# Moving part of the Strassen operand preparation for the up-projection into the output-projection loop, with pools regrouped and the first up-projection units interleaved with the last token transposes

A Trainium2 kernel in Tile, reviewed for correctness before it was run.

## The reference

~~~python
import math
import jax, jax.numpy as jnp
from jax import lax
import numpy as np
D_MODEL = 1024
BATCH = 1
SEQ = 1024
DEPTH = 1
DEC_BATCH = 8
DEC_SEQ = 16
PAST_LEN = 1024
CHUNK = 64
N_PAST_CHUNKS = 8
BAND = (N_PAST_CHUNKS + 1) * CHUNK
HEAD_DIM = 64
ATT_W = D_MODEL // 2
N_HEADS = ATT_W // HEAD_DIM
CONV_CH = D_MODEL - ATT_W
N_CONV_GROUPS = CONV_CH // HEAD_DIM
MIX_W = ATT_W + CONV_CH
PROJ_W = 3 * ATT_W + 3 * CONV_CH
CONV_W = 3
REL_CLIP = 128
D_FF = ((8 * D_MODEL // 3 + 127) // 128) * 128
EPS = 1e-6
NEG_INF = -1e30
SCALE = HEAD_DIM ** -0.5
kernel_name = "hybrid_streaming_encoder_step"
def rmsnorm(x, g):
    xf = x.astype(jnp.float32)
    y = xf * lax.rsqrt(jnp.mean(xf * xf, axis=-1, keepdims=True) + EPS)
    return (y * g.astype(jnp.float32)).astype(x.dtype)
def group_rmsnorm(x, g, groups):
    shp = x.shape
    xf = x.astype(jnp.float32).reshape(shp[:-1] + (groups, shp[-1] // groups))
    y = xf * lax.rsqrt(jnp.mean(xf * xf, axis=-1, keepdims=True) + EPS)
    return (y.reshape(shp) * g.astype(jnp.float32)).astype(x.dtype)
def causal_dwconv(u_ext, w):
    T = u_ext.shape[1] - (CONV_W - 1)
    out = w[0] * u_ext[:, 0:T]
    for i in range(1, CONV_W):
        out = out + w[i] * u_ext[:, i:i + T]
    return out
def rel_bias(table, q_off, k_off):
    idx = jnp.clip(q_off[:, None] - k_off[None, :], -REL_CLIP, REL_CLIP) + REL_CLIP
    return table[:, idx]
def band_softmax(qc, kb, vb, bias, mask):
    s = jnp.einsum('bcqhd,bckhd->bchqk', qc, kb).astype(jnp.float32) + bias.astype(jnp.float32)
    s = jnp.where(mask[None, :, None, None, :], s, NEG_INF)
    p = jax.nn.softmax(s, axis=-1).astype(vb.dtype)
    return jnp.einsum('bchqk,bckhd->bcqhd', p, vb)
def chunk_band_attention(q, k, v, table):
    Bn, T, H, Dh = q.shape
    nc = T // CHUNK
    qc = (q * SCALE).reshape(Bn, nc, CHUNK, H, Dh)
    pad = jnp.zeros((Bn, N_PAST_CHUNKS, CHUNK, H, Dh), k.dtype)
    def band(t):
        tp = jnp.concatenate([pad, t.reshape(Bn, nc, CHUNK, H, Dh)], axis=1)
        return jnp.concatenate([tp[:, s:s + nc] for s in range(N_PAST_CHUNKS + 1)], axis=2)
    kb, vb = band(k), band(v)
    k_off = jnp.arange(BAND) - N_PAST_CHUNKS * CHUNK
    bias = rel_bias(table, jnp.arange(CHUNK), k_off)
    slot_ok = (jnp.arange(nc)[:, None] + jnp.arange(N_PAST_CHUNKS + 1)[None, :]) >= N_PAST_CHUNKS
    mask = jnp.repeat(slot_ok, CHUNK, axis=1)
    out = band_softmax(qc, kb, vb, bias, mask)
    return out.reshape(Bn, T, H * Dh)
def cached_band_attention(q, k, v, table, ck, cv):
    Bn, Tn, H, Dh = q.shape
    Lc = ck.shape[1]
    kb = jnp.concatenate([ck, k], axis=1)[:, None]
    vb = jnp.concatenate([cv, v], axis=1)[:, None]
    k_off = jnp.arange(Lc + Tn) - Lc
    bias = rel_bias(table, jnp.arange(Tn), k_off)
    mask = jnp.ones((1, Lc + Tn), dtype=bool)
    out = band_softmax((q * SCALE)[:, None], kb, vb, bias, mask)
    return out.reshape(Bn, Tn, H * Dh)
def trunk_layer(x, attn_fn, conv_hist, ffn_hist, ln1, w_in, rel_table, conv_w, attn_g, conv_g,
                w_out, ln2, w_up, fconv_w, fconv_b, w_down):
    Bn, T, _ = x.shape
    h = rmsnorm(x, ln1)
    proj = h @ w_in
    q = proj[..., 0:ATT_W].reshape(Bn, T, N_HEADS, HEAD_DIM)
    k = proj[..., ATT_W:2 * ATT_W].reshape(Bn, T, N_HEADS, HEAD_DIM)
    v = proj[..., 2 * ATT_W:3 * ATT_W].reshape(Bn, T, N_HEADS, HEAD_DIM)
    o = 3 * ATT_W
    bg = proj[..., o:o + CONV_CH]
    cg = proj[..., o + CONV_CH:o + 2 * CONV_CH]
    hv = proj[..., o + 2 * CONV_CH:o + 3 * CONV_CH]
    att = attn_fn(q, k, v, rel_table)
    u_ext = jnp.concatenate([conv_hist, cg * hv], axis=1)
    z = bg * causal_dwconv(u_ext, conv_w)
    mixed = jnp.concatenate([group_rmsnorm(att, attn_g, N_HEADS),
                             group_rmsnorm(z, conv_g, N_CONV_GROUPS)], axis=-1) @ w_out
    x = x + mixed
    up = rmsnorm(x, ln2) @ w_up
    up_ext = jnp.concatenate([ffn_hist, up], axis=1)
    a = causal_dwconv(up_ext, fconv_w) + fconv_b
    x = x + (jax.nn.silu(a[..., :D_FF]) * a[..., D_FF:]) @ w_down
    return x, k, v, u_ext[:, -(CONV_W - 1):], up_ext[:, -(CONV_W - 1):]
def setup_inputs(seed: int = 0) -> dict:
    key = jax.random.key(seed)
    ks = jax.random.split(key, 24)
    f32 = jnp.float32
    att_cache = min(N_PAST_CHUNKS * CHUNK, PAST_LEN)
    n = lambda i, shape, s: jax.random.normal(ks[i], shape, f32) * s
    return {
        "x_prompt": n(0, (BATCH, SEQ, D_MODEL), 1.0),
        "x_sample": n(1, (DEC_BATCH, DEC_SEQ, D_MODEL), 1.0),
        "cache_attn_k": n(2, (DEPTH, DEC_BATCH, att_cache, N_HEADS, HEAD_DIM), 1.0),
        "cache_attn_v": n(3, (DEPTH, DEC_BATCH, att_cache, N_HEADS, HEAD_DIM), 1.0),
        "state_mix_conv": n(4, (DEPTH, DEC_BATCH, CONV_W - 1, CONV_CH), 1.0),
        "state_ffn_conv": n(5, (DEPTH, DEC_BATCH, CONV_W - 1, 2 * D_FF), 1.0),
        "ln1": 1.0 + n(6, (DEPTH, D_MODEL), 0.02),
        "w_in": n(7, (DEPTH, D_MODEL, PROJ_W), D_MODEL ** -0.5),
        "rel_table": n(8, (DEPTH, N_HEADS, 2 * REL_CLIP + 1), 0.2),
        "conv_w": n(9, (DEPTH, CONV_W, CONV_CH), CONV_W ** -0.5),
        "attn_g": 1.0 + n(10, (DEPTH, ATT_W), 0.02),
        "conv_g": 1.0 + n(11, (DEPTH, CONV_CH), 0.02),
        "w_out": n(12, (DEPTH, MIX_W, D_MODEL), MIX_W ** -0.5),
        "ln2": 1.0 + n(13, (DEPTH, D_MODEL), 0.02),
        "w_up": n(14, (DEPTH, D_MODEL, 2 * D_FF), D_MODEL ** -0.5),
        "fconv_w": n(15, (DEPTH, CONV_W, 2 * D_FF), CONV_W ** -0.5),
        "fconv_b": n(16, (DEPTH, 2 * D_FF), 0.01),
        "w_down": n(17, (DEPTH, D_FF, D_MODEL), D_FF ** -0.5),
        "final_norm": 1.0 + n(18, (D_MODEL,), 0.02),
    }
def reference(x_prompt, x_sample, cache_attn_k, cache_attn_v, state_mix_conv, state_ffn_conv,
              ln1, w_in, rel_table, conv_w, attn_g, conv_g, w_out, ln2, w_up, fconv_w, fconv_b,
              w_down, final_norm):
    Bp, Tp, _ = x_prompt.shape
    keep = min(N_PAST_CHUNKS * CHUNK, Tp)
    xp, xs = x_prompt, x_sample
    kp_l, vp_l, cp_l, fp_l = [], [], [], []
    ks_l, vs_l, cs_l, fs_l = [], [], [], []
    for l in range(DEPTH):
        w = (ln1[l], w_in[l], rel_table[l], conv_w[l], attn_g[l], conv_g[l], w_out[l],
             ln2[l], w_up[l], fconv_w[l], fconv_b[l], w_down[l])
        zc = jnp.zeros((Bp, CONV_W - 1, CONV_CH), xp.dtype)
        zf = jnp.zeros((Bp, CONV_W - 1, 2 * D_FF), xp.dtype)
        xp, kp, vp, cp, fp = trunk_layer(xp, chunk_band_attention, zc, zf, *w)
        kp_l.append(kp[:, Tp - keep:])
        vp_l.append(vp[:, Tp - keep:])
        cp_l.append(cp)
        fp_l.append(fp)
        ck, cv = cache_attn_k[l], cache_attn_v[l]
        samp_attn = lambda q, k, v, t, ck=ck, cv=cv: cached_band_attention(q, k, v, t, ck, cv)
        xs, kk, vv, cs, fs = trunk_layer(xs, samp_attn, state_mix_conv[l], state_ffn_conv[l], *w)
        ks_l.append(kk)
        vs_l.append(vv)
        cs_l.append(cs)
        fs_l.append(fs)
    y_prompt = rmsnorm(xp, final_norm)
    y_sample = rmsnorm(xs, final_norm)
    return (y_prompt, y_sample,
            jnp.stack(kp_l), jnp.stack(vp_l), jnp.stack(cp_l), jnp.stack(fp_l),
            jnp.stack(ks_l), jnp.stack(vs_l), jnp.stack(cs_l), jnp.stack(fs_l))
_first_inputs = setup_inputs
def setup_inputs(seed=0):
    import zlib
    import numpy as np
    out = dict(_first_inputs(seed))
    spreads = {}
    factors = {'attn_g': 4.968, 'conv_g': 5.15, 'ln2': 2.724, 'fconv_b': 8.0, 'final_norm': 2.885}
    for name, (base, spread) in spreads.items():
        noise = np.random.default_rng([zlib.crc32(name.encode()), seed]).standard_normal(out[name].shape)
        drawn = base * np.exp(spread * noise) if base else spread * noise
        out[name] = __import__('jax').numpy.asarray(drawn.astype(out[name].dtype))
    for name, factor in factors.items():
        out[name] = (out[name] * factor).astype(out[name].dtype)
    return out
_narrow_inputs = setup_inputs
def setup_inputs(seed=0):
    out = dict(_narrow_inputs(seed))
    wider = {'attn_g': 3.6, 'conv_g': 3.6, 'ln2': 3.03, 'final_norm': 3.25}
    for name, times in wider.items():
        mean = out[name].mean()
        out[name] = (mean + times * (out[name] - mean)).astype(out[name].dtype)
    return out
_drawn_inputs = setup_inputs
def setup_inputs(seed=0):
    import zlib
    import numpy as np
    out = dict(_drawn_inputs(seed))
    spreads = {}
    factors = {}
    for name, (base, spread) in spreads.items():
        noise = np.random.default_rng([zlib.crc32(name.encode()), seed]).standard_normal(out[name].shape)
        drawn = base * np.exp(spread * noise) if base else spread * noise
        out[name] = __import__('jax').numpy.asarray(drawn.astype(out[name].dtype))
    for name, factor in factors.items():
        out[name] = (out[name] * factor).astype(out[name].dtype)
    return out
~~~

## The kernel before

This version passed the check below.

Parts that the change does not touch are left out, as marked.

~~~python
from collections import deque
from contextlib import ExitStack
import numpy as np
import concourse.bass as bass
import concourse.tile as tile
from concourse import mybir
from concourse._compat import with_exitstack
F32 = mybir.dt.float32
R32 = mybir.dt.float32r
AF = mybir.ActivationFunctionType
ALU = mybir.AluOpType
P = 128
D = 1024
KT = 8
NB = 3
GT = 288
BT = 384
TOK = 1152
SEQ = 1024
NS = 8
TS = 16
NF = 22
PAIRS = 4
PAST = 512
NK = PAST + TS
EXT = 2 + SEQ + NS * (TS + 2)
CV = EXT - 2
EPS = 1e-6
NEG = -1e30
HT = TOK // 2
CH = HT // 2
NT = TOK // P
NCONV = 2
C_ID, C_ONE, C_IND, C_SM, C_SC, C_END = 0, 128, 129, 193, 197, 198
SFILL = (2, 1, 2, 1, 2, 1, 2, 1)
def PLAN(v, qk, mx):
    return [(v, 0, 9, 4), (qk, 1, 6, 14), (v, 1, 9, 22), (qk, 2, 6, 30), (mx, 0, 9, 40), (qk, 3, 6, 46), (mx, 1, 9, 62)]
def ext_parts(t, b):
    if b < 2:
        return [((0, BT), t[:, 2 + b * BT : 2 + (b + 1) * BT])]
    smp = t[:, 2 + SEQ :].rearrange("p (s w) -> p s w", w=TS + 2)
    return [((0, 256), t[:, 2 + 768 : 2 + SEQ]), ((256, 384), smp[:, :, 2 : TS + 2])]
def conv_parts(t, b):
    if b < 2:
        return [((0, BT), t[:, b * BT : (b + 1) * BT])]
    smp = t[:, 2 + SEQ : 2 + SEQ + NS * (TS + 2)].rearrange("p (s w) -> p s w", w=TS + 2)
# ... lines 47 to 52 left out
def body(ctx: ExitStack, tc: tile.TileContext, A: dict):
    nc = tc.nc
    PSUM = bass.MemoryType.PSUM
    act, vec, pool, pe, sync = nc.scalar, nc.vector, nc.gpsimd, nc.tensor, nc.sync
    cp = ctx.enter_context(tc.tile_pool(name="cp", bufs=1))
    dp = ctx.enter_context(tc.tile_pool(name="dp", bufs=1, space=bass.MemoryType.DRAM))
    early = ctx.enter_context(ExitStack())
    wp = early.enter_context(tc.tile_pool(name="wp", bufs=2))
    hp = early.enter_context(tc.tile_pool(name="hp", bufs=5))
    spst = ctx.enter_context(ExitStack())
    pa = spst.enter_context(tc.tile_pool(name="pa", bufs=4, space=PSUM))
    x2d = [dp.tile([P, D], F32, name=f"x2d{t}", tag=f"x2d{t}") for t in range(NT)]
    xnd = [dp.tile([P, 4, TOK], F32, name=f"xnd{n}", tag=f"xnd{n}") for n in range(2)]
    md = [dp.tile([P, TOK], F32, name=f"md{f}", tag=f"md{f}") for f in range(NF)]
    cst = cp.tile([P, C_END], F32, name="cst")
    vecs = cp.tile([P, 16], F32, name="vecs")
    cw = cp.tile([P, 4, 3], F32, name="cw")
    chist = cp.tile([P, 4, NS, 2], F32, name="chist")
    cpst = cp.tile([P, 4, 2], F32, name="cpst")
    RT = cp.tile([P, 9], F32, name="RT")
    ident = cst[:, C_ID : C_ID + P]
    selc = cst[:, C_SC : C_SC + 1]
    allone = cp.tile([P, 32], F32, name="allone")
# ... lines 76 to 79 left out
    def bank(name):
        return pa.tile([P, 512], F32, tag="a", name=name)
    def load_w(src, wh=None, wl=None, then=None):
        wr = wp.tile([P, 1024], F32, tag="wr", name="wr")
        if wh is None:
            wh = wp.tile([P, 1024], R32, tag="wh", name="wh")
            wl = wp.tile([P, 1024], R32, tag="wl", name="wl")
        for c in (slice(0, 512), slice(512, 1024)) if then else (slice(0, 1024),):
            sync.dma_start(wr[:, c], src[:, c])
            if then and c.start == 0:
                then()
            act.activation(wh[:, c], wr[:, c], AF.Copy)
            vec.tensor_tensor(wl[:, c], wr[:, c], wh[:, c].bitcast(F32), ALU.subtract)
        return wh, wl
    def mm3(ps, lh, ll, rh, rl, start, stop):
        pe.matmul(ps, lh, rh, start=start, stop=False)
        pe.matmul(ps, lh, rl, start=False, stop=False)
        pe.matmul(ps, ll, rh, start=False, stop=stop)
    def wide_mm3(ps, lh, ll, wh, wl, start, stop):
        for l, w, x, y in ((lh, wh, start, False), (lh, wl, False, False), (ll, wh, False, stop)):
            for n in range(2):
                pe.matmul(ps[n], l, w[:, 512 * n : 512 * n + 512], start=x, stop=y)
    def unit(w, H, L, b, ks=range(KT), ps=None):
        wh, wl = w
        ps = bank("pu")[:, :BT] if ps is None else ps
        for k in ks:
            c = slice(k * P, (k + 1) * P)
            bs = slice(b * BT, (b + 1) * BT)
            mm3(ps, wh[:, c], wl[:, c], H(k)[:, bs], L(k)[:, bs], k == 0, k == KT - 1)
        return ps
    def rsqrt(tp, ve, out=None, npart=P, tag="h", width=BT, bufs=3):
        r = tp.tile([P, width], F32, tag=tag, name="rsr", bufs=bufs)[:npart, : ve.shape[1]]
        t = tp.tile([P, width], F32, tag=tag, name="rst", bufs=bufs)[:npart, : ve.shape[1]]
# ... lines 113 to 119 left out
    def rstd_of(tp, rows, weight, rt, bank):
# ... lines 121 to 124 left out
        ve = tp.tile([P, 9], F32, tag="rv", name="ve", bufs=3)[:, :n]
        vec.tensor_scalar(ve, ps[:, :n], EPS, None, ALU.add)
        rsqrt(tp, ve, rt, tag="rv", width=9, bufs=3)
        yield
        per = 3 if n == 9 else n
        for lo in range(0, n, per):
            ps = bank("rb")
            for t in range(lo, lo + per):
                d = tp.tile([P, P], F32, tag="s", name="rd", bufs=4)
                vec.tensor_scalar(d, ident, 0.0, rt[:, t : t + 1], ALU.mult, ALU.add)
                pe.matmul(ps[:, (t - lo) * P : (t - lo + 1) * P], d, ident, start=True, stop=True)
            yield lo // per, ps[:, : per * P]
    def block_rstd(tp, part, sq, rt, bank):
        st = bank("st")
        n = part.shape[1]
        for k in range(KT):
            c = slice(32 * (k % 4), 32 * (k % 4) + 32)
            pe.matmul(st[c, :n], allone, sq(k), start=k < 4, stop=k >= 4)
        act.activation(part, st[:, :n], AF.Copy)
        yield
        rows = [part[:, t * P : (t + 1) * P] for t in range(n // P)]
        for got in rstd_of(tp, rows, selc, rt, bank):
            yield got and got[1]
    XH = [hp.tile([P, 4, TOK], R32, tag="H", name=f"XH{i}") for i in range(2)]
    XL = [hp.tile([P, 4, TOK], R32, tag="H", name=f"XL{i}") for i in range(2)]
# ... lines 150 to 153 left out
    AR = hp.tile([P, 4, TOK], F32, tag="H", name="AR")
    with ExitStack() as s2:
        p2a = s2.enter_context(tc.tile_pool(name="p2a", bufs=1))
        p2 = s2.enter_context(tc.tile_pool(name="p2", bufs=1))
        pst = spst.enter_context(tc.tile_pool(name="pst", bufs=1, space=PSUM))
        def big(dt=F32, name="t"):
            return p2.tile([P, EXT], dt, tag="t", name=name, bufs=4)
        def small(name, dt=F32):
            return p2.tile([P, BT], dt, tag="h", name=name, bufs=3)
        def scrap(name):
            return p2.tile([P, P], F32, tag="s", name=name, bufs=4)
        def half(name):
            return p2.tile([P, 9 * 256], F32, tag="V2", name=name, bufs=2)
        def x_tiles():
            return [p2a.tile([P, 2, BT], F32, tag="k4", name="xr", bufs=6) for _ in range(4)]
        def load_x(b, xr, qs=range(4)):
            for q in qs:
                sync.dma_start(xr[q], A["x"][b, :, 2 * q : 2 * q + 2])
            return xr
        def split_x(b, xr):
            bs = slice(b * BT, (b + 1) * BT)
            for k in range(KT):
                v = xr[k // 2][:, k % 2]
                act.activation(xh(k)[:, bs], v, AF.Copy, scale=ln1[:, k : k + 1])
                vec.scalar_tensor_tensor(
                    xl(k)[:, bs], v, ln1[:, k : k + 1], xh(k)[:, bs].bitcast(F32), ALU.mult, ALU.subtract
                )
            for q in range(4):
# ... lines 182 to 185 left out
        def wide(name):
            return pst.tile([P, 1024], F32, tag="T" if name == "rs" else "S", name=name)
        def group_norm(srcs, gains):
            st = bank("pg")
            for n, src in enumerate(srcs):
                for b in range(4):
                    sq = small("gsq")[:, :GT]
                    act.activation(sq, src[:, b * GT : (b + 1) * GT], AF.Square)
                    pe.matmul(st[32 * b : 32 * b + 32, :GT], ind[n], sq, start=n == 0, stop=n == 1)
# ... lines 195 to 216 left out
        VH = {}
        def v_tile(hf, w, tt):
            ps = bank("pv")[:, :256]
            for k in range(KT):
# ... lines 221 to 226 left out
            act.activation(VH[hf][:, tt * 256 : (tt + 1) * 256], ps, AF.Copy, scale=RT[:, tt : tt + 1])
        def v_done(hf):
            v = VH[hf].rearrange("p (t c) -> p t c", t=9)
            pool.dma_start(A["vout"][:, :, hf * 256 : (hf + 1) * 256], v[:, 4:9])
            pool.tensor_copy(VS[:, hf * 256 : (hf + 1) * 256], v[:, 8])
        def v_half(hf):
            w = [load_w(A["wv"][hf, q]) for q in range(2)]
            VH[hf] = half(f"VH{hf}")
# ... lines 235 to 239 left out
        selr = p2.tile([P, 2, P], R32, name="selr")
        RB = p2.tile([P, TOK], F32, name="RB")
        NKt = p2.tile([P, PAIRS, P], F32, name="NKt")
        VS = p2.tile([P, 512], F32, name="VS")
        QK = {}
# ... lines 245 to 257 left out
        def project_qk(g):
            wq = load_w(A["win"][g])
            QF = big(name="QF")
# ... lines 261 to 264 left out
            KF = big(name="KF")
# ... lines 266 to 270 left out
        def stacks(QF, KF, hd):
            own = slice(64 * hd, 64 * hd + 64)
            oth = slice(64 - 64 * hd, 128 - 64 * hd)
            QS, KH, KL = (p2a.tile([P, SEQ], R32, tag="k4", name=n, bufs=6) for n in ("QS", "KH", "KL"))
# ... lines 275 to 281 left out
        def load_bias(h):
            bt = p2a.tile([P, 640], F32, tag="P", name="bt", bufs=6)
# ... lines 284 to 287 left out
        def softmax(S, bias, n, halves):
            SC = p2a.tile([P, 640], F32, tag="P", name="SC", bufs=6)
            nl = p2.tile([P, 2], F32, tag="nl", name="nl", bufs=3)
# ... lines 291 to 304 left out
        def prompt_front(i, st, bt):
            QS, KH, KL = st
            kt0 = max(0, i - 4)
            n = (i - kt0 + 1) * P
            S = pst.tile([P, 1024], F32, tag="S", name="S")
# ... lines 310 to 318 left out
        def prompt_back(SC, n):
            T = pst.tile([P, 1024], F32, tag="T", name="T")
# ... lines 321 to 323 left out
        def prompt_pv(h, i, pt):
            O = bank("po")
# ... lines 326 to 339 left out
        def load_kc(g, j):
            KC = []
            for q in range(2):
                kc = p2a.tile([P, 2, NK], F32, tag="k4", name="KC", bufs=6)
# ... lines 344 to 349 left out
        def load_vc(g, j):
            VC = []
            for q in range(2):
                vc = p2a.tile([P, 2, 4, P], F32, tag="k4", name="VC", bufs=6)
# ... lines 354 to 357 left out
        def load_sb(g):
            SB = p2a.tile([P, 640], F32, tag="P", name="SB", bufs=6)
# ... lines 360 to 374 left out
        def sample_front(g, j, SB, KC, qb):
            np_ = scrap("NP").rearrange("p (s t) -> p s t", s=NS)
            pool.memset(np_, 0.0)
            S = pst.tile([P, 1024], F32, tag="S", name="S")
# ... lines 379 to 391 left out
        def sample_t(SC, np_):
            T = pst.tile([P, 1024], F32, tag="T", name="T")
# ... lines 394 to 397 left out
        def sample_pv(g, j, PT, l, VC):
            O = bank("pso")
# ... lines 400 to 419 left out
        ZH = {}
# ... lines 421 to 461 left out
        def defer(n, f):
            later.append([n, f])
        def fill(n):
            while n > 0 and fillers:
                try:
                    next(fillers[0])
                except StopIteration:
                    fillers.popleft()
# ... lines 470 to 486 left out
        QF, KF = big(name="QF"), big(name="KF")
# ... lines 488 to 518 left out
        def finish(prev):
            h, i, p = prev
            prompt_back(p[0], p[2])
            pair.append(p)
        for t, (h, i) in enumerate(flow):
            if i == 6 and 1 <= h < 7:
                st[h + 1] = stacks(*QK[(h + 1) // 2], (h + 1) % 2)
                bt[h + 1] = load_bias(h + 1)
# ... lines 527 to 545 left out
        SB = {0: load_sb(0)}
        KC, VC = {order[0]: load_kc(*order[0])}, {order[0]: load_vc(*order[0])}
        QB = {order[0]: load_qb(*order[0])}
        outs = []
        for n, (g, j) in enumerate(order):
            if j == 0 and g + 1 < PAIRS:
                SB[g + 1] = load_sb(g + 1)
            if n + 1 < len(order):
# ... lines 554 to 562 left out
            fill(SFILL[n] - 1)
            outs.append((g, j, sample_pv(g, j, SC, l, VC[g, j])))
            if n + 1 < len(order):
                VC[order[n + 1]] = load_vc(*order[n + 1])
# ... lines 567 to 570 left out
        MH, ML = ([hp.tile([P, 4, TOK], R32, tag="H", name=n) for _ in range(2)] for n in ("MH", "ML"))
# ... lines 572 to 579 left out
        def split_m(k, parts=1):
            src = AR[:, k] if k < 4 else ZH[(k - 4) // 2][:, (k % 2) * TOK : (k % 2 + 1) * TOK]
            for p in range(parts):
                ps = slice(p * TOK // parts, (p + 1) * TOK // parts)
                act.activation(mh(k)[:, ps], src[:, ps], AF.Copy)
                (pool if k in (2, 3) else vec).tensor_tensor(ml(k)[:, ps], src[:, ps], mh(k)[:, ps].bitcast(F32), ALU.subtract)
        def wide2(name):
            t = wide(name)
# ... lines 588 to 592 left out
        def out_rows(k, ts, acc):
            wh, wl = wo[k]
            for t in ts:
                rows = slice(t * P, (t + 1) * P)
                wide_mm3(acc[t], mh(k)[:, rows], ml(k)[:, rows], wh, wl, k == 0, k == KT - 1)
        def group0(ks):
            for k in ks:
                if k + 1 < KT and k + 1 not in wo:
                    wo[k + 1] = load_w(A["wout"][k + 1])
                out_rows(k, (2, 0, 1), acc)
# ... lines 603 to 605 left out
        run_later()
        for k in (3, 4, 5):
            split_m(k)
        group0((2, 3, 4, 5))
        run_later()
        assert not later
        for k in (6, 7):
            split_m(k, 3)
        group0((6, 7))
        pool.dma_start(A["cpout"], cpst)
        pool.dma_start(A["csout"], chist)
    def tok_norm(tp, x, ss, t):
        sq = tp.tile([P, D], F32, tag="sq", name="sq")
        act.activation(sq, x, AF.Square, scale=D**-0.5, accum_out=ss[:, t : t + 1])
    def tok_rstd(tp, ss, lo, hi):
        ve = tp.tile([P, 9], F32, tag="rv", name="ve", bufs=6)[:, : hi - lo]
        vec.tensor_scalar(ve, ss[:, lo:hi], EPS, None, ALU.add)
        rsqrt(tp, ve, RT[:, lo:hi], tag="rv", width=9, bufs=6)
    HH, HL = MH, ML
    first = {}
    with ExitStack() as so:
        po = so.enter_context(tc.tile_pool(name="po", bufs=1, reuse_waits="tile"))
        lnb = po.tile([P, D], F32, name="lnb")
        ss = po.tile([P, NT], F32, name="ss")
        sync.dma_start(lnb, A["gains"][0])
        X2 = {}
        def load_xt(t):
            X2[t] = po.tile([P, D], F32, tag="x2", name="x2", bufs=4)
            sync.dma_start(X2[t], A["xt"][t])
        def add_x(t, ps):
            x2 = X2[t]
            for n in range(2):
                c = slice(512 * n, 512 * n + 512)
                vec.tensor_tensor(x2[:, c], ps[n], x2[:, c], ALU.add)
            tok_norm(po, x2, ss, t)
            pool.dma_start(x2d[t], x2)
        def turn(t):
            xn = po.tile([P, D], F32, tag="xn", name="xn", bufs=2)
            vec.scalar_tensor_tensor(xn, X2.pop(t), RT[:, t : t + 1], lnb, ALU.mult, ALU.mult)
            T = quad("T")
            for c in range(KT):
                pe.transpose(T[:, c * P : (c + 1) * P], xn[:, c * P : (c + 1) * P], ident)
            cols = slice(t * P, (t + 1) * P)
            for n in range(2):
                src = T[:, 512 * n : 512 * n + 512].rearrange("p (c t) -> p c t", c=4)
                hi, lo = HH[n][:, :, cols], HL[n][:, :, cols]
                raw = po.tile([P, 4, P], F32, tag="raw", name="raw", bufs=4)
                act.activation(raw, src, AF.Copy)
                act.activation(hi, raw, AF.Copy)
                vec.tensor_tensor(lo, raw, hi.bitcast(F32), ALU.subtract)
                sync.dma_start(xnd[n][:, :, cols], raw)
        for t in (2, 0, 1):
            load_xt(t)
        wo = {k: load_w(A["wout"][k]) for k in range(2)}
        for t in (2, 0, 1):
            add_x(t, acc[t])
        tok_rstd(po, ss, 0, 3)
        spst.close()
        pq = ctx.enter_context(tc.tile_pool(name="pq", bufs=4, space=PSUM, reuse_waits="tile"))
        def quad(name):
            return pq.tile([P, 1024], F32, tag="q", name=name)
        for g in (1, 2):
            ts = range(3 * g, 3 * g + 3)
            for k in range(KT):
                if k + 1 < KT and k + 1 not in wo:
                    wo[k + 1] = load_w(A["wout"][k + 1])
                if k == 0:
                    acc = {}
                    for t in ts:
                        q = quad("acc")
                        acc[t] = [q[:, :512], q[:, 512:]]
                out_rows(k, ts, acc)
                if k in (1, 3, 5):
                    turn(3 * g - 3 + k // 2)
                    load_xt(3 * g + k // 2)
            wo.clear()
            for n in (0, 1):
                if g == 1:
                    wo[n] = load_w(A["wout"][n])
                else:
                    first[n * NF] = load_w(A["wup"][n * NF])
            for t in ts:
                add_x(t, acc[t])
            tok_rstd(po, ss, 3 * g, 3 * g + 3)
        def up_unit(w, hf):
            wh, wl = w
            ps = quad("up")
            for n in range(2):
                bs = slice(hf * HT + n * CH, hf * HT + (n + 1) * CH)
                for k in range(KT):
                    c = slice(k * P, (k + 1) * P)
                    mm3(
                        ps[:, 512 * n : 512 * n + CH],
                        wh[:, c],
                        wl[:, c],
                        HH[k // 4][:, k % 4, bs],
                        HL[k // 4][:, k % 4, bs],
                        k == 0,
                        k == KT - 1,
                    )
            return ps
        ups = {}
        for n in (0, NF):
            ups[n] = up_unit(first[n], 0)
            if n == 0:
                turn(6)
        turn(7)
        turn(8)
    s3 = ctx.enter_context(ExitStack())
    p3 = s3.enter_context(tc.tile_pool(name="p3", bufs=1, reuse_waits="tile"))
    T1 = hp.tile([P, 8, HT], R32, tag="H", name="T1")
    T2, T3, T4 = (p3.tile([P, 8, HT], R32, tag=f"T{n}", name=f"T{n}") for n in (2, 3, 4))
    l1 = p3.tile([P, 1024], R32, name="l1")
    fhist = p3.tile([P, 2 * NF, NS, 2], F32, name="fhist")
    fpst = p3.tile([P, 2 * NF, 2], F32, name="fpst")
    fw = p3.tile([P, 2 * NF, 4], F32, name="fw")
    sync.dma_start(fhist, A["fhist"])
    sync.dma_start(fw, A["fw"])
    def t_sums():
        for k in range(4):
            raw = []
            for tag, i, j in (("sa", 0, 0), ("sb", 0, 1), ("r1", 1, 0), ("r2", 1, 1)):
                r = p3.tile([P, HT], F32, tag=tag, name="raw")
                sync.dma_start(r, xnd[i][:, k, j * HT : (j + 1) * HT])
                raw.append(r)
            b11, b12, b21, b22 = raw
            vec.tensor_tensor(b11, b12, b11, ALU.subtract)
            vec.tensor_tensor(b12, b22, b12, ALU.subtract)
            vec.tensor_tensor(b22, b22, b11, ALU.subtract)
            vec.tensor_tensor(b21, b21, b22, ALU.subtract)
            for T, r in ((T1, b11), (T3, b12), (T2, b22), (T4, b21)):
                act.activation(T[:, k], r, AF.Copy)
                vec.tensor_tensor(T[:, 4 + k], r, T[:, k].bitcast(F32), ALU.subtract)
            yield
    def halves(t):
        return t.rearrange("p (a c) -> p a c", a=2)
    def evict(dst, ps, hf, plus=None):
        if hf == 0:
            parts = [(halves(dst[:, 2 : 2 + HT]), halves(ps)[:, :, :CH], plus and halves(plus))]
        else:
            smp = dst[:, 2 + SEQ :].rearrange("p (s w) -> p s w", w=TS + 2)[:, :, 2 : TS + 2]
            n = SEQ - HT - CH
            parts = [(dst[:, 2 + HT : 2 + HT + CH], ps[:, :CH], plus and plus[:, :CH])]
            parts.append((dst[:, 2 + HT + CH : 2 + SEQ], ps[:, 512 : 512 + n], plus and plus[:, CH : CH + n]))
            parts.append((smp, like(ps[:, 512 + n : 512 + CH], smp), plus and like(plus[:, CH + n :], smp)))
        for d, p, s in parts:
            if s is None:
                act.activation(d, p, AF.Copy)
            else:
                vec.tensor_tensor(d, p, s, ALU.add)
    def new_ext(n):
        ext = p3.tile([P, EXT], F32, tag="eg" if n < NF else "ev", name="ext")
# ... lines 758 to 761 left out
    def conv(n, ext):
# ... lines 763 to 765 left out
        cv = p3.tile([P, EXT], F32, tag="cg" if n < NF else "cv", name="cv")
        act.activation(cv[:, :CV], ext[:, 0:CV], AF.Identity, scale=fw[:, n, 0:1], bias=fw[:, n, 3:4])
        for i in (1, 2):
            vec.scalar_tensor_tensor(cv[:, :CV], ext[:, i : i + CV], fw[:, n, i : i + 1], cv[:, :CV], ALU.mult, ALU.add)
        if n < NF:
            act.activation(cv[:, :CV], cv[:, :CV], AF.Silu)
        return cv
    def gate(f, ga, va):
# ... lines 774 to 777 left out
        ms = p3.tile([P, P], F32, tag="ms", name="ms")
# ... lines 779 to 781 left out
    SH = [HH[0][:, i, HT : HT + 512] for i in range(4)]
    SL = [HL[0][:, i, HT : HT + 512] for i in range(4)]
    class Pair:
        def __init__(self, f):
            self.f = f
            self.w1 = wp.tile([P, 1024], F32, tag="wr", name="w1")
            self.w2 = wp.tile([P, 1024], F32, tag="wh", name="w2")
            sync.dma_start(self.w1, A["wup"][f])
            sync.dma_start(self.w2, A["wup"][NF + f])
            self.a11, self.a12 = self.w1[:, :512], self.w1[:, 512:]
            self.a21, self.a22 = self.w2[:, :512], self.w2[:, 512:]
        def split1(self):
            self.h1 = wp.tile([P, 1024], R32, tag="wl", name="h1")
            act.activation(self.h1, self.w1, AF.Copy)
            vec.tensor_tensor(l1, self.w1, self.h1.bitcast(F32), ALU.subtract)
        def sums(self):
            self.r1, self.r2 = (p3.tile([P, HT], F32, tag=t, name=t)[:, :512] for t in ("r1", "r2"))
            vec.tensor_tensor(self.r1, self.a21, self.a22, ALU.add)
            vec.tensor_tensor(self.r2, self.r1, self.a11, ALU.subtract)
        def split_s(self, i):
            raw = self.r2 if i % 2 else self.r1
            if i == 2:
                vec.tensor_tensor(raw, self.a11, self.a21, ALU.subtract)
            if i == 3:
                vec.tensor_tensor(raw, self.a12, raw, ALU.subtract)
            act.activation(SH[i], raw, AF.Copy)
            vec.tensor_tensor(SL[i], raw, SH[i].bitcast(F32), ALU.subtract)
        def split22(self):
            w = wp.tile([P, 1024], R32, tag="wl", name="w22")
            self.h22, self.l22 = w[:, :512], w[:, 512:]
            act.activation(self.h22, self.a22, AF.Copy)
            vec.tensor_tensor(self.l22, self.a22, self.h22.bitcast(F32), ALU.subtract)
    def product(ps, ah, al, bh, bl, start):
        for n in range(2):
            for k in range(4):
                c = slice(k * P, (k + 1) * P)
                bs = slice(n * CH, (n + 1) * CH)
                dst = ps[:, 512 * n : 512 * n + CH]
                for m, (l, r) in enumerate(((ah, bh), (ah, bl), (al, bh))):
                    pe.matmul(
                        dst,
                        l[:, c],
                        r[:, k, bs],
                        start=start and k == 0 and m == 0,
                        stop=k == 3 and m == 2,
                        skip_group_check=True,
                    )
    def b(i, j):
        return HH[i][:, :, j * HT : (j + 1) * HT], HL[i][:, :, j * HT : (j + 1) * HT]
    def t(T):
        return T[:, :4], T[:, 4:]
    def snap(ps, tag):
        s = p3.tile([P, HT], F32, tag=tag, name="snap")
        act.activation(halves(s), halves(ps)[:, :, :CH], AF.Copy)
        return s
    tail = [None, None]
    early_d = []
    def d_rows(i, f):
        return md[f][:, 512 * i : 512 * i + 512]
    def d_cols(f, j):
        return A["wdn"][f][:, 512 * j : 512 * j + 512]
    def split(dst, raw):
        hi, lo = dst
        act.activation(hi, raw, AF.Copy)
        vec.tensor_tensor(lo, raw, hi.bitcast(F32), ALU.subtract)
        return dst
    class Early:
        def __init__(self, gs, pool_, tag, raw_tag, sample_tag):
            e = pool_.tile([P, 8, HT], R32, tag=tag, name="E").rearrange("p a b -> p (a b)")
            smp = p3.tile([P, HT], F32, tag=sample_tag, name="es")
            self.steps = []
            for n, g in enumerate(gs):
                f, o = NF // 2 + g, n * 2304
                raw = wp.tile([P, 1024], F32, tag=raw_tag, name="er")
                sync.dma_start(raw[:, :512], d_rows(0, f))
                sync.dma_start(raw[:, 512:], d_cols(f, 0))
                sync.dma_start(smp[:, n * P : (n + 1) * P], md[f][:, SEQ:])
                parts = []
                for src, w in ((raw[:, :512], 512), (raw[:, 512:], 512), (smp[:, n * P : (n + 1) * P], P)):
                    parts.append(((e[:, o : o + w], e[:, o + w : o + 2 * w]), src))
                    o += 2 * w
                self.steps.append(parts)
        def split(self):
            return [[split(dst, raw) for dst, raw in parts] for parts in self.steps]
    def fast_pair(p, nxt):
        a, ext = quad("A"), {}
        product(a, p.h1[:, :512], l1[:, :512], *b(0, 0), True)
        after, gate_prev = tail
        after()
        s1 = snap(a, "sa")
        bb = quad("B")
        product(bb, p.h1[:, 512:], l1[:, 512:], *b(1, 0), True)
        gate_prev()
        eg = new_ext(p.f)
        evict(eg, bb, 0, s1)
        if nxt:
            nxt.split1()
        product(a, SH[1], SL[1], *t(T2), False)
        s2 = snap(a, "sb")
        if nxt:
            nxt.sums()
            nxt.split_s(1)
        else:
            early_d.append(Early((0, 1), p3, "T2", "wr", "r1"))
        c = quad("C")
        product(c, SH[0], SL[0], *t(T1), True)
        s5 = snap(c, "sa")
        if nxt:
            nxt.split_s(0)
        else:
            early_d.append(Early((2, 3), hp, "H", "wh", "r2"))
        product(a, SH[2], SL[2], *t(T3), False)
        ev = new_ext(NF + p.f)
        evict(ev, a, 1, s5)
        if nxt:
            nxt.split_s(2)
# ... lines 898 to 901 left out
        else:
            early_d[0] = early_d[0].split()
        ga = conv(p.f, eg)
        if not nxt:
            early_d[1] = early_d[1].split()
        product(a, p.h22, p.l22, *t(T4), False)
        if nxt:
            nxt.split22()
        va = []
        def after():
            evict(ev, a, 0)
            va.append(conv(NF + p.f, ev))
        tail[:] = after, lambda: gate(p.f, ga, va[0])
    making = t_sums()
    p = None
    for f in range(NCONV):
        last = f == NCONV - 1
        ext = {n: new_ext(n) for n in (f, NF + f)}
        w = first if f == 0 else {n: load_w(A["wup"][n]) for n in (f, NF + f)}
        for hf in (1, 0) if last else (0, 1):
            for n in (f, NF + f):
                ps = ups[n] if (f, hf) == (0, 0) else up_unit(w[n], hf)
                evict(ext[n], ps, hf)
                if (f, hf, n) != (0, 0, 0):
                    next(making, None)
                if last and hf == 0:
                    if n == f:
                        p = Pair(NCONV)
# ... lines 930 to 935 left out
        if last:
            p.split_s(2)
            p.split_s(3)
            p.split22()
        va = conv(NF + f, ext[NF + f])
        gate(f, ga, va)
    tail[:] = lambda: None, lambda: None
    while p is not None:
        nxt = Pair(p.f + 1) if p.f + 1 < NF else None
        fast_pair(p, nxt)
        p = nxt
# ... lines 947 to 949 left out
    pool.dma_start(A["fsout"], fhist)
    s3.close()
    early.close()
    p4 = ctx.enter_context(tc.tile_pool(name="p4", bufs=1, reuse_waits="tile"))
    HF = NF // 2
    X, Y = ([quad(n) for _ in range(2)] for n in "XY")
    X, Y = ([q[n // 2][:, 512 * (n % 2) : 512 * (n % 2) + 512] for n in range(4)] for q in (X, Y))
    def flat(name="f"):
        return p4.tile([P, 512], F32, tag="f", name=name, bufs=80)
    def load(src, name="f"):
        t = flat(name)
        sync.dma_start(t, src)
        return t
    def parts(raw):
        return split([p4.tile([P, 512], R32, tag="w", name="w", bufs=16) for _ in range(2)], raw)
    def load_s(f):
        t = p4.tile([P, P], F32, tag="sr", name="sr", bufs=6)
        sync.dma_start(t, md[f][:, SEQ:])
        return t
    def parts_s(raw):
        t = p4.tile([P, 2 * P], R32, tag="sw", name="sw", bufs=4)
        return split((t[:, :P], t[:, P:]), raw)
    def rows(ps, a, b, start, stop):
        for m, (l, r) in enumerate(((a[0], b[0]), (a[0], b[1]), (a[1], b[0]))):
            pe.matmul(ps, l, r, start=start and m == 0, stop=stop and m == 2, skip_group_check=True)
    def d_product(ps, a, b, start, stop):
        for t in range(4):
            c = slice(t * P, (t + 1) * P)
            rows(ps[t], (a[0][:, c], a[1][:, c]), b, start, stop)
    def minus(out, a, b):
        vec.tensor_tensor(out, a, b, ALU.subtract)
    KEPT, YT = {}, {}
    def step_p2(g):
        f = HF + g
        first = g == 0
        last = g == HF - 1
        def fetch():
# ... lines 987 to 989 left out
        def run(ops):
            a, b, s = ops
            d_product(X, a, b, first, last)
            rows(Y[3], s, b, first, last)
            if last:
                YT["sL"] = flat("y")
                act.activation(YT["sL"], Y[3], AF.Copy)
                for t in range(4):
                    YT[t, 0] = flat("y")
                    act.activation(YT[t, 0], X[t], AF.Copy)
        return fetch, make, run
    def step_p1(g):
        first = g == 0
        last = g == HF - 1
        def fetch():
            KEPT["b11", g] = load(d_cols(g, 0), "b11")
            KEPT["a11", g] = load(d_rows(0, g), "a11")
            return load_s(g)
        def make(raw):
            return parts(KEPT["a11", g]), parts(KEPT["b11", g]), parts_s(raw)
        def run(ops):
            a, b, s = ops
            d_product(Y, a, b, first, last)
            rows(X[0], s, b, first, last)
            if last:
                vec.tensor_tensor(YT["sL"], X[0], YT["sL"], ALU.add)
# ... lines 1016 to 1018 left out
    def step_p5(g):
        def fetch():
            for n, src in (("a21", d_rows(1, g)), ("a22", d_rows(1, HF + g)), ("b12", d_cols(g, 1)), ("b22", d_cols(HF + g, 1))):
                KEPT[n, g] = load(src, n)
        def make(_):
            s1, t1 = flat("s1"), flat("t1")
            vec.tensor_tensor(s1, KEPT["a21", g], KEPT["a22", g], ALU.add)
            minus(t1, KEPT["b12", g], KEPT["b11", g])
            KEPT["s1", g], KEPT["t1", g] = s1, t1
            return parts(s1), parts(t1)
        def run(ops):
            d_product(X, *ops, g == 0, g == HF - 1)
            if g == HF - 1:
                for t in range(4):
                    YT[4 + t, 1] = flat("y")
                    act.activation(YT[4 + t, 1], X[t], AF.Copy)
        return fetch, make, run
    def step_p6(g):
        def make(_):
            s2, t2 = KEPT.pop(("a22", g)), KEPT.pop(("b11", g))
            minus(s2, KEPT.pop(("s1", g)), KEPT.pop(("a11", g)))
            minus(t2, KEPT.pop(("b22", g)), KEPT.pop(("t1", g)))
            KEPT["s2", g], KEPT["t2", g] = s2, t2
            return parts(s2), parts(t2)
        def run(ops):
            d_product(Y, *ops, False, g == HF - 1)
            if g == HF - 1:
                for t in range(4):
                    YT[t, 1] = flat("y")
                    act.activation(YT[t, 1], Y[t], AF.Copy)
        return None, make, run
    def step_p7(g):
        def fetch():
            return load(d_rows(0, g)), load(d_cols(HF + g, 1))
        def make(raw):
            a, b = raw
            minus(a, a, KEPT.pop(("a21", g)))
            minus(b, b, KEPT.pop(("b12", g)))
            return parts(a), parts(b)
        def run(ops):
# ... lines 1059 to 1120 left out
    fnb = p4.tile([P, D], F32, name="fnb")
    ss4 = p4.tile([P, NT, 2], F32, name="ss4")
# ... lines 1123 to 1130 left out
    def square(t, n):
        v = half_of(t, n)
        sq = p4.tile([P, 512], F32, tag="sq", name="sq")
# ... lines 1134 to 1136 left out
    def finish(t):
        k = tile_of(t)
        ve = p4.tile([P, 9], F32, tag="rv", name="ve", bufs=9)[:, :1]
# ... lines 1140 to 1174 left out
def kernel(**inputs):
# ... lines 1176 to 1237 left out
    A = {}
    for k, v in ins.items():
        A[k] = nc.dram_tensor("in_" + k, v.shape, mybir.dt.from_np(v.dtype), kind="ExternalInput").ap()
    for k, s in outs.items():
        A[k] = nc.dram_tensor("out_" + k, s, F32, kind="ExternalOutput").ap()
# ... lines 1243 to 1265 left out
~~~

## The change

The Strassen combinations T1 to T4 of the normalised activations used to be built entirely after the output projection. The change builds the first `EARLY` = 192 columns of each half during the second output-projection group, from strips reloaded from the `xnd` scratch, and leaves the other 384 columns for the convolution pairs. T2 to T4 move to their own pool `pt`, which outlives `po`, and the scratch tiles in `po` are trimmed to make room. The second first-round up unit is split into chunks so that the last transposes sit between matmuls.

~~~diff
--- before.py
+++ after.py
@@ -30,8 +30,9 @@
 HT = TOK // 2
 CH = HT // 2
 NT = TOK // P
 NCONV = 2
+EARLY = 6 * P - HT
 C_ID, C_ONE, C_IND, C_SM, C_SC, C_END = 0, 128, 129, 193, 197, 198
 SFILL = (2, 1, 2, 1, 2, 1, 2, 1)
 def PLAN(v, qk, mx):
     return [(v, 0, 9, 4), (qk, 1, 6, 14), (v, 1, 9, 22), (qk, 2, 6, 30), (mx, 0, 9, 40), (qk, 3, 6, 46), (mx, 1, 9, 62)]
@@ -614,16 +615,34 @@
         group0((6, 7))
         pool.dma_start(A["cpout"], cpst)
         pool.dma_start(A["csout"], chist)
     def tok_norm(tp, x, ss, t):
-        sq = tp.tile([P, D], F32, tag="sq", name="sq")
+        sq = tp.tile([P, D], F32, tag="xn", name="sq", bufs=2)
         act.activation(sq, x, AF.Square, scale=D**-0.5, accum_out=ss[:, t : t + 1])
     def tok_rstd(tp, ss, lo, hi):
         ve = tp.tile([P, 9], F32, tag="rv", name="ve", bufs=6)[:, : hi - lo]
         vec.tensor_scalar(ve, ss[:, lo:hi], EPS, None, ALU.add)
         rsqrt(tp, ve, RT[:, lo:hi], tag="rv", width=9, bufs=6)
     HH, HL = MH, ML
     first = {}
+    s3 = ctx.enter_context(ExitStack())
+    pt = s3.enter_context(tc.tile_pool(name="pt", bufs=1, reuse_waits="tile"))
+    T1 = hp.tile([P, 8, HT], R32, tag="H", name="T1")
+    T2, T3, T4 = (pt.tile([P, 8, HT], R32, tag=f"T{n}", name=f"T{n}") for n in (2, 3, 4))
+    def t_sums(raws, c):
+        for k in range(4):
+            raw = raws()
+            for r, (i, j) in zip(raw, ((0, 0), (0, 1), (1, 0), (1, 1))):
+                sync.dma_start(r, xnd[i][:, k, j * HT + c.start : j * HT + c.stop])
+            b11, b12, b21, b22 = raw
+            vec.tensor_tensor(b11, b12, b11, ALU.subtract)
+            vec.tensor_tensor(b12, b22, b12, ALU.subtract)
+            vec.tensor_tensor(b22, b22, b11, ALU.subtract)
+            vec.tensor_tensor(b21, b21, b22, ALU.subtract)
+            for T, r in ((T1, b11), (T3, b12), (T2, b22), (T4, b21)):
+                act.activation(T[:, k, c], r, AF.Copy)
+                vec.tensor_tensor(T[:, 4 + k, c], r, T[:, k, c].bitcast(F32), ALU.subtract)
+            yield
     with ExitStack() as so:
         po = so.enter_context(tc.tile_pool(name="po", bufs=1, reuse_waits="tile"))
         lnb = po.tile([P, D], F32, name="lnb")
         ss = po.tile([P, NT], F32, name="ss")
@@ -648,9 +667,9 @@
             cols = slice(t * P, (t + 1) * P)
             for n in range(2):
                 src = T[:, 512 * n : 512 * n + 512].rearrange("p (c t) -> p c t", c=4)
                 hi, lo = HH[n][:, :, cols], HL[n][:, :, cols]
-                raw = po.tile([P, 4, P], F32, tag="raw", name="raw", bufs=4)
+                raw = po.tile([P, 4, P], F32, tag="raw", name="raw", bufs=3)
                 act.activation(raw, src, AF.Copy)
                 act.activation(hi, raw, AF.Copy)
                 vec.tensor_tensor(lo, raw, hi.bitcast(F32), ALU.subtract)
                 sync.dma_start(xnd[n][:, :, cols], raw)
@@ -663,8 +682,11 @@
         spst.close()
         pq = ctx.enter_context(tc.tile_pool(name="pq", bufs=4, space=PSUM, reuse_waits="tile"))
         def quad(name):
             return pq.tile([P, 1024], F32, tag="q", name=name)
+        def strips():
+            return [po.tile([P, EARLY], F32, name="strip", tag=f"strip{n}") for n in range(4)]
+        making = t_sums(strips, slice(0, EARLY))
         for g in (1, 2):
             ts = range(3 * g, 3 * g + 3)
             for k in range(KT):
                 if k + 1 < KT and k + 1 not in wo:
@@ -677,8 +699,10 @@
                 out_rows(k, ts, acc)
                 if k in (1, 3, 5):
                     turn(3 * g - 3 + k // 2)
                     load_xt(3 * g + k // 2)
+                if g == 2 and k > 3:
+                    next(making)
             wo.clear()
             for n in (0, 1):
                 if g == 1:
                     wo[n] = load_w(A["wout"][n])
@@ -686,58 +710,33 @@
                     first[n * NF] = load_w(A["wup"][n * NF])
             for t in ts:
                 add_x(t, acc[t])
             tok_rstd(po, ss, 3 * g, 3 * g + 3)
+        def up_chunk(ps, w, hf, n):
+            wh, wl = w
+            bs = slice(hf * HT + n * CH, hf * HT + (n + 1) * CH)
+            for k in range(KT):
+                c = slice(k * P, (k + 1) * P)
+                h, l = HH[k // 4][:, k % 4, bs], HL[k // 4][:, k % 4, bs]
+                mm3(ps[:, 512 * n : 512 * n + CH], wh[:, c], wl[:, c], h, l, k == 0, k == KT - 1)
         def up_unit(w, hf):
-            wh, wl = w
             ps = quad("up")
             for n in range(2):
-                bs = slice(hf * HT + n * CH, hf * HT + (n + 1) * CH)
-                for k in range(KT):
-                    c = slice(k * P, (k + 1) * P)
-                    mm3(
-                        ps[:, 512 * n : 512 * n + CH],
-                        wh[:, c],
-                        wl[:, c],
-                        HH[k // 4][:, k % 4, bs],
-                        HL[k // 4][:, k % 4, bs],
-                        k == 0,
-                        k == KT - 1,
-                    )
+                up_chunk(ps, w, hf, n)
             return ps
-        ups = {}
-        for n in (0, NF):
-            ups[n] = up_unit(first[n], 0)
-            if n == 0:
-                turn(6)
+        ups = {0: up_unit(first[0], 0), NF: quad("up")}
+        turn(6)
+        up_chunk(ups[NF], first[NF], 0, 0)
         turn(7)
         turn(8)
-    s3 = ctx.enter_context(ExitStack())
+        up_chunk(ups[NF], first[NF], 0, 1)
     p3 = s3.enter_context(tc.tile_pool(name="p3", bufs=1, reuse_waits="tile"))
-    T1 = hp.tile([P, 8, HT], R32, tag="H", name="T1")
-    T2, T3, T4 = (p3.tile([P, 8, HT], R32, tag=f"T{n}", name=f"T{n}") for n in (2, 3, 4))
     l1 = p3.tile([P, 1024], R32, name="l1")
     fhist = p3.tile([P, 2 * NF, NS, 2], F32, name="fhist")
     fpst = p3.tile([P, 2 * NF, 2], F32, name="fpst")
     fw = p3.tile([P, 2 * NF, 4], F32, name="fw")
     sync.dma_start(fhist, A["fhist"])
     sync.dma_start(fw, A["fw"])
-    def t_sums():
-        for k in range(4):
-            raw = []
-            for tag, i, j in (("sa", 0, 0), ("sb", 0, 1), ("r1", 1, 0), ("r2", 1, 1)):
-                r = p3.tile([P, HT], F32, tag=tag, name="raw")
-                sync.dma_start(r, xnd[i][:, k, j * HT : (j + 1) * HT])
-                raw.append(r)
-            b11, b12, b21, b22 = raw
-            vec.tensor_tensor(b11, b12, b11, ALU.subtract)
-            vec.tensor_tensor(b12, b22, b12, ALU.subtract)
-            vec.tensor_tensor(b22, b22, b11, ALU.subtract)
-            vec.tensor_tensor(b21, b21, b22, ALU.subtract)
-            for T, r in ((T1, b11), (T3, b12), (T2, b22), (T4, b21)):
-                act.activation(T[:, k], r, AF.Copy)
-                vec.tensor_tensor(T[:, 4 + k], r, T[:, k].bitcast(F32), ALU.subtract)
-            yield
     def halves(t):
         return t.rearrange("p (a c) -> p a c", a=2)
     def evict(dst, ps, hf, plus=None):
         if hf == 0:
@@ -881,9 +880,9 @@
         if nxt:
             nxt.sums()
             nxt.split_s(1)
         else:
-            early_d.append(Early((0, 1), p3, "T2", "wr", "r1"))
+            early_d.append(Early((0, 1), pt, "T2", "wr", "r1"))
         c = quad("C")
         product(c, SH[0], SL[0], *t(T1), True)
         s5 = snap(c, "sa")
         if nxt:
@@ -911,9 +910,11 @@
         def after():
             evict(ev, a, 0)
             va.append(conv(NF + p.f, ev))
         tail[:] = after, lambda: gate(p.f, ga, va[0])
-    making = t_sums()
+    def quarters():
+        return [p3.tile([P, HT], F32, tag=t, name="raw")[:, EARLY:] for t in ("sa", "sb", "r1", "r2")]
+    making = t_sums(quarters, slice(EARLY, HT))
     p = None
     for f in range(NCONV):
         last = f == NCONV - 1
         ext = {n: new_ext(n) for n in (f, NF + f)}
~~~

## The check

The check is the build for the chip, then a run in the instruction-level simulator with its race detector on. The run must end, and the outputs must be finite and agree with the reference within bounds. The ways it can end:

A. it passes
B. a data race: two accesses to the same memory (SBUF, PSUM or DRAM) that nothing orders, a PSUM bank conflict among them
C. a semaphore race: a wait that different increments can meet, or an increment or clear that is not ordered with a wait and can change what the wait sees
D. deadlock or hang: instructions wait on each other for ever, whether the build finds the cycle, the simulator stops, or the run times out
E. NaN or inf turns up in an output or on the way
F. wrong values: finite, but they differ from the reference by more than the check allows
G. a read of memory that was never written or still holds another tile's data, or an access out of bounds
H. the build refuses the kernel: no space, an operand or instruction that the hardware rules do not allow, or a check of the builder such as low-precision accumulation
I. the chip stops the program with an error

## The review, before the run

**SBUF space.** `pt` is now open together with `po`, so this is the first thing to count, in bytes per partition.
- `cp` is about 1.4 KB as far as its tiles are shown.
- `wp` is 3·2·4096 = 24576, `hp` is 5·18432 = 92160 and `pt` is 3·18432 = 55296.
- `po` is `lnb` 4096, `x2` 16384, `xn` 8192, `raw` 3·2048, strips 4·768 and `rv`/`ss` about 450, near 38.3 KB.
- The sum is about 211.8 KB. The Trainium skill's SBUF page leaves about 208 KiB = 212992 after the descriptor scratch. It fits with about 1 KB spare, and a fourth `raw` buffer would not.

Later, `pt` plus `p3` equals the old `p3`.

**Pool order.** `s3` holds `pt`, then `po` opens and closes, then `p3` enters `s3`. `s3.close()` precedes `early.close()`, so the order is stack-like.

**H slots.** T1 is first written in group 2. `AR` was last read by `split_m(0..3)`, so four M tiles and T1 fill the five slots. Safe.

**Shared `xn` tag.** `sq` is written by one activation and never read. `xn` is read by eight transposes. All accesses of each of these tiles stand before the first write of the tag's next tile, so here two slots with in-order first writes cannot block each other.

**Strips.** There is one buffer per tag. Trip k+1 reloads after trip k's subtractions and splits, which Tile orders. The second generator's `quarters` slices are 384 wide and match `slice(EARLY, HT)`. Four trips of each generator are consumed: k = 4..7 for the first, and seven available `next` calls for the second.

**PSUM.** `pq` has four quads. Group 2 holds three `acc` quads plus one `T`. Afterwards the two `ups` quads leave two for `turn`. `up_chunk` puts n = 0 and n = 1 in separate banks, each with its own `start` and `stop`. Splitting the unit around `turn(7)` and `turn(8)` therefore clears nothing. Half 0 needs tokens 0..575, from tiles 0..4, which were turned before.

**Early `T2` reuse.** `Early((0, 1), pt, "T2", ...)` follows the pool move, with the same slot and shape.

**DRAM scratch `xnd`: least trust.** The writer is `sync.dma_start(xnd[n][:, :, cols], raw)` in `turn(t)`, which fills 128 token columns. The reader is `xnd[i][:, k, j * HT + c.start : j * HT + c.stop]` with c = 0..192.
- j = 0 reads columns 0..191, from tiles 0 and 1.
- j = 1 reads columns 576..767, from tiles 4 and 5.

So every trip needs `turn(5)` to have been issued.

In group 2, `turn(3 * g - 3 + k // 2)` gives `turn(3)` at k = 1, `turn(4)` at k = 3 and `turn(5)` at k = 5. The new line is `if g == 2 and k > 3: next(making)`, so the first trip runs at k = 4, before `turn(5)`.

That trip loads `xnd[0][:, 0, 576:768]` and `xnd[1][:, 0, 576:768]`. Columns 640..767 have never been written, because each `xnd` tag has its own DRAM tile and only tiles 0..4 have been stored. Tile orders conflicting accesses by program order, so it makes the later store wait for this read. It cannot move the read after the store. The trips at k = 5, 6 and 7 come after `turn(5)` and are sound.

**Consequence.** The simulator fills unwritten memory with NaN, so strip columns 64..191 of `b12` and `b22` are NaN.
- `b12 - b11`, `b22 - b12`, `b22 - b11` and `b21 - b22` spread it to all four raw tiles.
- T1 to T4 then hold NaN in `[:, 0, 64:192]` and in the matching low parts `[:, 4, 64:192]`.
- `quarters` rewrites only columns 192..575, so nothing repairs them.
- Every `fast_pair` product that reads one of T1 to T4 contracts over k = 0 and carries NaN into `ext`, the convolution, the gate, `md` and `y_prompt`.

No race goes with it, since the read and the later write are ordered. The split into high and low parts is otherwise the same arithmetic as before.

The remaining doubt is whether the tool reports the NaN or the unwritten read itself.

Chances: A 4%, B 2%, C 1%, D 3%, E 50%, F 4%, G 32%, H 3%, I 1%.

Forecast: E

## The result

The version produced NaN or inf.

~~~text
NonfiniteError: xnd0_78 has 16384 nan elements, 66.66666666666666%
~~~

## The repair

A later version passed the same check. Against the failing version:

~~~diff
--- before.py
+++ after.py
@@ -691,21 +691,21 @@
             for k in range(KT):
                 if k + 1 < KT and k + 1 not in wo:
                     wo[k + 1] = load_w(A["wout"][k + 1])
                 if k == 0:
                     acc = {}
                     for t in ts:
                         q = quad("acc")
                         acc[t] = [q[:, :512], q[:, 512:]]
                 out_rows(k, ts, acc)
-                if k in (1, 3, 5):
-                    turn(3 * g - 3 + k // 2)
-                    load_xt(3 * g + k // 2)
+                if k in (1, 2, 3):
+                    turn(3 * g - 4 + k)
+                    load_xt(3 * g - 1 + k)
                 if g == 2 and k > 3:
                     next(making)
             wo.clear()
             for n in (0, 1):
                 if g == 1:
                     wo[n] = load_w(A["wout"][n])
                 else:
                     first[n * NF] = load_w(A["wup"][n * NF])
             for t in ts:
~~~

## Why

The fault is an order error between the new early build of T1 to T4 and the token transposes that feed it. `turn(t)` is the only shown writer of `xnd`. It stores 128 token columns per tile with `sync.dma_start(xnd[n][:, :, cols], raw)`.

The new generator reads the scratch back with `sync.dma_start(r, xnd[i][:, k, j * HT + c.start : j * HT + c.stop])`. With `c = slice(0, EARLY)`, `EARLY = 6 * P - HT` = 192 and `HT` = 576, j = 0 reads columns 0 to 191 (tiles 0 and 1). j = 1 reads columns 576 to 767 (tiles 4 and 5).

In the failing version, group 2 runs `turn(3 * g - 3 + k // 2)` at k = 1, 3 and 5, which is `turn(3)`, `turn(4)` and `turn(5)`. The line `if g == 2 and k > 3:` starts the generator at k = 4, so its first trip runs while tile 5 is still unwritten.

That trip's first load, from `xnd[0]` with j = 0, reads tiles 0 and 1, which have been stored. Its second load, `xnd[0]` with j = 1, covers 128 partitions by 192 columns, or 24576 elements. Tile 4 ends at column 639, so columns 640 to 767 were never written: 128 by 128 = 16384 elements, two thirds of the access. The message reads "xnd0_78 has 16384 nan elements, 66.66666666666666%", which matches in name, count and share. The checker therefore objected to the source of this load, before the subtractions of that trip.

Tile's tracking does not prevent this. It keeps conflicting accesses in program order, and in program order the read stands before the store of tile 5.

The repair changes `if k in (1, 3, 5):` to `if k in (1, 2, 3):` and the call to `turn(3 * g - 4 + k)`. In group 2 this gives `turn(3)`, `turn(4)` and `turn(5)` at k = 1, 2 and 3. The stores of all three are now in program order before the first `next(making)` at k = 4, and Tile makes each load wait for the store that it reads. This is a cure: the strips now hold the written activations, and the repaired version passed.

`load_xt(3 * g - 1 + k)` loads the same tiles 3g, 3g + 1 and 3g + 2 as before, so it keeps the index in step with the new k values. Group 1 also issues its second and third transposes at earlier k values. No generator trip runs there, so that part has nothing to do with the fault. The trips at k = 5, 6 and 7 were sound already, because `turn(5)` stands above `next(making)` in the k = 5 iteration.

The run stopped at that second load, so it does not show how far the NaN would have travelled. It also does not show the same read of `xnd[1]` failing, although the code gives it the same unwritten columns.

## On a chip

It would do harm on a chip: the load would take whatever bytes lay in columns 640 to 767 of the scratch and build wrong T1 to T4 columns, which `quarters` never rewrites, so `y_prompt` would be wrong unless those bytes happened to be right, and no line shown would report it. This rests on the code, where no line shown writes those columns before the read; nothing shown says what bytes a chip would find there.

## The review in hindsight

The review named both the cause and the case. The deciding step was to turn the slice bounds into token tiles, giving "So every trip needs `turn(5)` to have been issued", and then to list the k at which each `turn` and the first `next(making)` run. Its unwritten columns 640..767 are 128 of the 192 that the load reads, which is exactly the share that the tool printed.

One part went further than the run did. The consequence is traced through the subtractions, `fast_pair` and the gate to `y_prompt`, while the message names the source `xnd0`, so the simulator objected at the load itself. The review left this open as "whether the tool reports the NaN or the unwritten read itself"; the tool did it at the read, as a nonfinite error.

Its SBUF sum came within about 1 KB of the limit. The later version, with the same allocations, was built and passed, which supports the conclusion that it fits.

## What to carry to other kernels

When work that reads a scratch tensor is moved earlier, turn each read's slice into the producer tiles it needs and check that the last of them is issued before the first consumer trip, trip by trip. A framework that orders accesses by program order will keep a read that stands before its write in front of that write. A slice that spans a tile boundary can be partly written, so check every tile that it touches, not only the first.
